# A change to a kernel

A Trainium2 kernel in raw Bass. Each change is traced through the code before it is run; then its result is given, and at the end why.

## The inputs

From the reference program:

~~~python
D_MODEL = 1024
BATCH = 1
SEQ = 256
DEPTH = 2
CHUNK = 64
POOL_WIDTH = D_MODEL // 4
POOL_WINDOWS = (2, 4, 8, 16)
POOL_GROUPS = len(POOL_WINDOWS)
POOL_GROUP_DIM = POOL_WIDTH // POOL_GROUPS
CONV_WIDTH = D_MODEL // 4
CONV_KERNEL = 31
ATTN_HEADS = 8
HEAD_DIM = 64
ATTN_WIDTH = ATTN_HEADS * HEAD_DIM
N_BRANCH = 3
Q_BLOCK = 128
D_FF = 2816
N_EXPERTS = 8
TOP_K = 2
D_FF_EXPERT = 3584
EPS = 1e-6
N_DENSE = (DEPTH + 1) // 2
N_MOE = DEPTH // 2
OFF_POOL = 0
OFF_CONV = OFF_POOL + POOL_WIDTH
OFF_Q = OFF_CONV + 2 * CONV_WIDTH
OFF_K = OFF_Q + ATTN_WIDTH
OFF_V = OFF_K + ATTN_WIDTH
OFF_F = OFF_V + ATTN_WIDTH
OFF_G = OFF_F + ATTN_HEADS
IN_COLS = OFF_G + N_BRANCH * D_MODEL
kernel_name = "hybrid_pool_conv_fox_moe_trunk"
_drawn_inputs = setup_inputs
def setup_inputs(seed: int = 0) -> dict:
    key = jax.random.key(seed)
    ks = jax.random.split(key, 32)
    L, D = DEPTH, D_MODEL
    nrm = lambda k, shape, fan_in: jax.random.normal(k, shape, jnp.float32) * (fan_in ** -0.5)
    gain = lambda k, shape: 1.0 + 0.05 * jax.random.normal(k, shape, jnp.float32)
    small = lambda k, shape: 0.02 * jax.random.normal(k, shape, jnp.float32)
    return {
        "x": jax.random.normal(ks[0], (BATCH, SEQ, D), jnp.float32),
        "g_mix": gain(ks[1], (L, D)),
        "w_in": nrm(ks[2], (L, D, IN_COLS), D),
        "b_gate": small(ks[3], (L, N_BRANCH * D)),
        "b_forget": jax.random.uniform(ks[4], (L, ATTN_HEADS), jnp.float32, 1.0, 6.0),
        "pool_w": nrm(ks[5], (L, POOL_GROUPS, POOL_GROUP_DIM, POOL_GROUP_DIM), POOL_GROUP_DIM),
        "pool_scale": gain(ks[6], (L, POOL_WIDTH)),
        "conv_w": nrm(ks[7], (L, CONV_KERNEL, CONV_WIDTH), CONV_KERNEL),
        "conv_b": small(ks[8], (L, CONV_WIDTH)),
        "conv_ln_g": gain(ks[9], (L, CONV_WIDTH)),
        "conv_ln_b": small(ks[10], (L, CONV_WIDTH)),
        "q_norm_g": gain(ks[11], (L, HEAD_DIM)),
        "k_norm_g": gain(ks[12], (L, HEAD_DIM)),
        "w_br_pool": nrm(ks[13], (L, POOL_WIDTH, D), POOL_WIDTH),
        "w_br_conv": nrm(ks[14], (L, CONV_WIDTH, D), CONV_WIDTH),
        "w_br_attn": nrm(ks[15], (L, ATTN_WIDTH, D), ATTN_WIDTH),
        "w_out": nrm(ks[16], (L, D, D), D),
        "g_ffn": gain(ks[17], (L, D)),
        "ffn_w1": nrm(ks[18], (N_DENSE, D, D_FF), D),
        "ffn_w3": nrm(ks[19], (N_DENSE, D, D_FF), D),
        "ffn_w2": nrm(ks[20], (N_DENSE, D_FF, D), D_FF),
        "router_w": nrm(ks[21], (N_MOE, D, N_EXPERTS), D),
        "exp_w1": nrm(ks[22], (N_MOE, N_EXPERTS, D, D_FF_EXPERT), D),
        "exp_w3": nrm(ks[23], (N_MOE, N_EXPERTS, D, D_FF_EXPERT), D),
        "exp_w2": nrm(ks[24], (N_MOE, N_EXPERTS, D_FF_EXPERT, D), D_FF_EXPERT),
    }
def setup_inputs(seed=0):
    import zlib
    import numpy as np
    out = dict(_drawn_inputs(seed))
    spreads = {}
    factors = {'b_gate': 2.678, 'conv_ln_b': 2.748, 'k_norm_g': 3.007}
    for name, (base, spread) in spreads.items():
        noise = np.random.default_rng([zlib.crc32(name.encode()), seed]).standard_normal(out[name].shape)
        drawn = base * np.exp(spread * noise) if base else spread * noise
        out[name] = __import__('jax').numpy.asarray(drawn.astype(out[name].dtype))
    for name, factor in factors.items():
        out[name] = (out[name] * factor).astype(out[name].dtype)
    return out
~~~

## The kernel

This version passes the check below. Parts that the changes do not touch are left out, as marked.

~~~python
from contextlib import ExitStack
import numpy as np
import concourse.bass as bass
from concourse import mybir
F32 = mybir.dt.float32
F32R = mybir.dt.float32r
I32 = mybir.dt.int32
U32 = mybir.dt.uint32
ALU = mybir.AluOpType
ACT = mybir.ActivationFunctionType
AX_X = mybir.AxisListType.X
P = 128
D = 1024
KC = D // P
S = 256
TT = S // P
# ... lines 17 to 47 left out
MOE0 = BASE[1] + MIX_PIECES
UNITS = 37
# ... lines 50 to 55 stand in the diff
HIGH_ORDER = {0: 1, 4: 2, 5: 3, 6: 4, 7: 5, 2: 6}
LOW_ORDER = {0: 1, 4: 2, 5: 3, 6: 4, 2: 5, 7: 6}
def pieces_of_mixer(l, w_in, w_br_pool, w_br_conv, w_br_attn, w_out):
    win = w_in[l].rearrange("(k p) n -> p k n", p=P)
    wout = w_out[l].rearrange("(k p) n -> p k n", p=P)
    attn = w_br_attn[l].rearrange("(k p) n -> p k n", p=P)
# ... lines 62 to 65 left out
    out += [(attn[:, :, 512 * i:512 * i + 512], 4) for i in range(2)]
# ... lines 67 to 69 left out
def trunk(nc, xt, consts, params, w_in, w_br_pool, w_br_conv, w_br_attn, w_out,
          ffn_w1, ffn_w3, ffn_w2, exp_w1, exp_w3, exp_w2, out):
    with ExitStack() as ctx:
        def sb(name, shape, dt=F32):
            return ctx.enter_context(nc.sbuf_tensor(name, shape, dt))
        def sem(name):
            return ctx.enter_context(nc.semaphore(name))
        bank = [ctx.enter_context(nc.psum_tensor(f"bank{i}", [P, 512], F32)) for i in range(8)]
# ... lines 78 to 80 left out
        xT = sb("xT", [P, KC, S])
# ... lines 82 to 86 left out
        rt = sb("rt", [P, 512])
        rinv = sb("rinv", [P, 512])
# ... lines 89 to 94 stand in the diff
                return mix.enter_context(nc.sbuf_tensor(name, shape, dt))
            fg = mb("fg", [P, 6, TT * HEADS])
            half = mb("half_bias", [P, 24])
            gate = mb("gate", [P, 24, S])
# ... lines 99 to 101 left out
            vt = mb("vt", [P, TT, 512])
# ... lines 103 to 106 left out
            prob = mb("prob", [P, 2, 384])
            probT = mb("probT", [P, 384])
# ... lines 109 to 114 stand in the diff
        pooled = gate[:, 16:18, :]
        zero = sb("zero", [P, 512], F32R)
# ... lines 117 to 124 left out
        xacc = sb("xacc", [P, TT, D])
# ... lines 126 to 136 left out
        cnt = sb("cnt", [P, 6, 8])
        over = sb("over", [P, EXTRA_JOBS, 8])
# ... lines 139 to 156 stand in the diff
        def A(l, i, n=1):
            return par[:, l, i:i + n]
        ident = C(C_IDENT)
        def fold(ap, k):
            return ap.rearrange("p (k n) -> p k n", k=k)
        def num(c, r):
            return c if isinstance(r, int) and r == 0 else r * RAW + c
        def unit_ready(eng, l, u):
            if UNIT_LAST[u]:
                eng.wait_ge(s["used"], BASE[l] + UNIT_PIECE[u] + 1)
            else:
# ... lines 168 to 174 stand in the diff
                eng.wait_ge(s["unit_used_dve"], len(DVE_UNITS) * (nn // 2) + DVE_UNITS.index(33 + m) + 1)
        def load_piece(sp, c, r, src, k):
            if not (isinstance(r, int) and c < RAW):
                sp.wait_ge(s["split_done"], num(c - RAW + 1, r))
            sp.dma_start(fold(raw[c % RAW][:], k), src).then_inc(raw_in[c % RAW], 16)
        def split_high(act, c, r=0):
            act.wait_ge(raw_in[c % RAW], 16 * (c // RAW + 1) if isinstance(r, int) else r * 16 + 16 * (c // RAW + 1))
            if not (isinstance(r, int) and c < SPLIT):
                act.wait_ge(s["used"], num(c - SPLIT + 1, r))
            nc.scalar.activation(wh[c % SPLIT][:], raw[c % RAW][:], ACT.Copy).then_inc(s["high_done"], 1)
        def split_low(dve, c, r=0):
            dve.wait_ge(s["high_done"], num(c + 1, r))
            nc.vector.tensor_tensor(wl[c % SPLIT][:], raw[c % RAW][:], wh[c % SPLIT][:].bitcast(F32),
                                    ALU.subtract).then_inc(s["split_done"], 1)
        def take_piece(pe, c, r=0, k=KC):
            pe.wait_ge(s["split_done"], num(c + 1, r))
            return fold(wh[c % SPLIT][:], k), fold(wl[c % SPLIT][:], k)
        def products(pe, dst, terms, start=True, stop=True):
            for i, (lh, ll, rh, rl) in enumerate(terms):
                pe.matmul(dst, lh, rh, start=start and i == 0, stop=False)
                pe.matmul(dst, lh, rl, start=False, stop=False)
                last = pe.matmul(dst, ll, rh, start=False, stop=stop and i == len(terms) - 1)
            return last
# ... lines 198 to 204 stand in the diff
            d2 = ffn_w2[0].rearrange("(b k p) n -> b p k n", p=P, k=2)
            for l in range(DEPTH):
                for n, (src, k) in enumerate(pieces_of_mixer(l, w_in, w_br_pool, w_br_conv, w_br_attn, w_out)):
                    load_piece(sp, BASE[l] + n, 0, src, k)
                    if l == 0 and n == 1:
                        sp.dma_start(cst[:], consts).then_inc(s["const_in"], 16)
                if l == 0:
                    load_piece(sp, DENSE0, 0, d1[:, :, 0:S], KC)
                    load_piece(sp, DENSE0 + 1, 0, d3[:, :, 0:S], KC)
                    with sp.Fori(0, (DENSE_BLOCKS - 1) // 2) as i:
                        for u in range(2):
                            c = DENSE0 + 2 + 3 * u
                            at = bass.ds(i * (2 * S) + (u + 1) * S, S)
                            load_piece(sp, c, i, d1[:, :, at], KC)
# ... lines 219 to 240 left out
            sp.wait_ge(s["jobs_ready"], 1)
# ... lines 242 to 244 left out
            sp.wait_ge(s["m_add"], njobs * 4 + 4)
            sp.dma_start(out.rearrange("b (t p) d -> p (b t) d", p=P), xacc[:]).then_inc(s["stored"], 16)
            sp.wait_ge(s["stored"], 16)
        @block.gpsimd
        def _(pool):
            for l in range(DEPTH):
                lf = fg[:, 5, :].rearrange("p (t h) -> p t h", t=TT)
                pool.wait_ge(s["decay_in"], l + 1)
                for h in range(HEADS):
                    if h >= 2:
                        pool.wait_ge(s["scores"], 8 * l + h - 1)
                    for k, (m, tile) in enumerate(((C_UPTO, 0), (C_UPTO, 1), (C_ONES, 0))):
                        nc.gpsimd.tensor_scalar(decay[:, h % 2, k, :], C(m), lf[:, tile, h:h + 1], None,
                                                ALU.mult).then_inc(s["decays"], 1)
# ... lines 259 to 264 stand in the diff
            def norm(nn):
                act.wait_ge(s["norm_stats"], nn + 1)
                nc.scalar.activation(rt[:, 0:S], bank[3][:, 0:S], ACT.Sqrt, bias=A(0, A_EPS),
                                     scale=1.0 / D).then_inc(s["norm_root"], 1)
                for g in range(4):
                    act.wait_ge(s["norm_h"], 8 * nn + 2 * g + 2)
                    nc.scalar.activation(hH[:, 2 * g:2 * g + 2, :], hf[:, 2 * g:2 * g + 2, :],
                                         ACT.Copy).then_inc(s["h_high_done"], 1)
            def mixer(l):
# ... lines 274 to 276 left out
                act.wait_ge(s["f_soft"], 2 * l + 1)
                nc.scalar.activation(fg[:, 2, :], fg[:, 1, :], ACT.Exp, scale=-1.0).then_inc(s["act_step"], 1)
                act.wait_ge(s["act_step"], 2 * l + 1)
                nc.scalar.activation(fg[:, 3, :], fg[:, 2, :], ACT.Ln, bias=C(C_ONES)[:, 0:1]).then_inc(s["act_step"], 1)
                def gate_out(u):
# ... lines 282 to 288 stand in the diff
                    act.wait_ge(s["merged"], 4 * l + m + 1)
                    nc.scalar.activation(hH[:, 2 * m:2 * m + 2, :], hf[:, 2 * m:2 * m + 2, :], ACT.Copy,
                                         scale=0.5).then_inc(s["merged_high"], 1)
                for n in range(3, MIX_PIECES):
                    if 16 <= n <= 23:
                        h = n - 16
                        act.wait_ge(s["prob_t"], 8 * l + h + 1)
                        if h:
                            act.wait_ge(s["pv"], 8 * l + h)
                        nc.scalar.activation(probT[:], bank[6][:, 0:384], ACT.Copy).then_inc(s["prob_t_out"], 1)
                    if 14 <= n <= 21:
                        h = n - 14
                        act.wait_ge(s["max_done"], 2 * (8 * l + h) + 2)
                        for t, (a, z) in enumerate(((0, 128), (128, 384))):
                            nc.scalar.activation(prob[:, h % 2, a:z], bank[4 + h % 2][:, a:z], ACT.Exp,
                                                 bias=negmax[:, h % 2, t:t + 1],
                                                 accum_out=psum_[:, h % 2, t:t + 1]).then_inc(s["exp_done"], 1)
                    if n == 13:
                        act.wait_ge(s["pooled_ready"], l + 1)
                        nc.scalar.activation(pooled, fold(bank[3][:], 2), ACT.Copy).then_inc(s["pool_in_ready"], 1)
                    if n == 15:
                        act.wait_ge(s["y_full"], 2 * l + 1)
# ... lines 311 to 318 stand in the diff
                    if n == 22:
                        act.wait_ge(s["ln_var"], l + 1)
                        nc.scalar.activation(rt[:, 0:S], bank[3][:, S:2 * S], ACT.Sqrt, bias=A(0, A_EPS),
                                             scale=1.0 / 256).then_inc(s["ln_root"], 1)
                    if n == 23:
                        act.wait_ge(s["ln_v"], 2 * l + 2)
                        nc.scalar.activation(cs[:], cv[:], ACT.Tanh, scale=0.5).then_inc(s["ln_th"], 1)
                    if n == 24:
                        act.wait_ge(s["y_full"], 2 * l + 2)
                        nc.scalar.activation(yH[:, 2:4, :], yf[:], ACT.Copy).then_inc(s["y_high_done"], 1)
                    if n == 27:
                        merged_high(2)
                        merged_high(3)
# ... lines 332 to 338 stand in the diff
                        nc.scalar.activation(cs[:].rearrange("p c t -> p (c t)"), bank[1][:], ACT.Tanh,
                                             scale=0.5).then_inc(s["unit_used_act"], 1)
                    if 6 <= n <= 9:
                        u = n - 4
                        act.wait_ge(s["qk_stats"], 4 * l + u - 1)
                        if u > P_Q:
                            act.wait_ge(s["unit_used_dve"], len(DVE_UNITS) * l + DVE_UNITS.index(u - 1) + 1)
                        q = u < P_K
                        nc.scalar.activation(rt[:], bank[6 + u % 2][:], ACT.Sqrt,
                                             bias=A(0, A_EPS64 if q else A_EPS),
                                             scale=1.0 if q else 1.0 / HD).then_inc(s["qk_root"], 1)
                    if 9 <= n <= 11:
# ... lines 351 to 359 stand in the diff
                squares(2 * l + 1, 0)
# ... lines 361 to 367 left out
            def dense():
                norm(1)
                def block_steps(par_, before):
                    act.wait_ge(s["used"], before * 3 + (DENSE0 + 2))
                    nc.scalar.activation(sl[:], bank[par_][:], ACT.Silu).then_inc(s["d_silu"], 1)
                    act.wait_ge(s["d_mult"], before + 1)
                    nc.scalar.activation(gH[:], gu[:], ACT.Copy).then_inc(s["d_high"], 1)
# ... lines 375 to 387 left out
            def experts():
                norm(3)
                for f in range(8):
                    act.wait_ge(s["fill"], f + 1)
                    dst = (htH if f < 4 else htL)[:, f % 4 // 2, 512 * (f % 2):512 * (f % 2) + 512]
# ... lines 393 to 398 stand in the diff
                    nc.scalar.activation(dst, fold(bank[GATHER_BANKS[g]][:], 4), ACT.Copy).then_inc(s["m_gout"], 1)
                def y_out(j):
                    act.wait_ge(s["m_zero"], 1)
                    act.wait_ge(s["used"], j * JOB_PIECES + MOE0)
                    for h in range(2):
                        nc.scalar.activation(ysb[:, 512 * h:512 * h + 512], bank[2 + h][:], ACT.Copy).then_inc(s["m_yout"], 1)
                def t_high(count):
                    act.wait_ge(s["m_t"], count)
                    nc.scalar.activation(gH[:], bank[4][:], ACT.Copy).then_inc(s["m_high"], 1)
                def silu(up_done):
                    act.wait_ge(s["used"], up_done)
# ... lines 410 to 414 left out
                with act.Fori(0, njobs) as j:
# ... lines 416 to 436 left out
                        gather_out(g, j * 4 + 4)
# ... lines 438 to 443 stand in the diff
            split_high(act, 1)
            act.wait_ge(s["par_in"], 16)
            for l in range(DEPTH):
                nc.scalar.activation(half[:], A(l, A_BGATE, 24), ACT.Copy, scale=0.5).then_inc(s["wf_high"], 1)
                nc.scalar.activation(wfH[:], A(l, A_WF, 256), ACT.Copy).then_inc(s["wf_high"], 1)
                if l == 0:
                    act.wait_ge(s["const_in"], 16)
# ... lines 451 to 453 left out
        def _(dve):
# ... lines 455 to 460 left out
            def norm(nn):
                dve.wait_ge(s["norm_root"], nn + 1)
                nc.vector.reciprocal(rinv[:, 0:S], rt[:, 0:S]).then_inc(s["norm_step"], 1)
# ... lines 464 to 476 left out
            def mixer(l):
# ... lines 478 to 490 left out
                nc.vector.tensor_scalar(fg[:, 4, :], fg[:, 0, :], 0.0, None, ALU.min).then_inc(s["f_soft"], 1)
                taps = [(c, k) for k in range(TAPS) for c in range(CONVC)]
                tapped = [0]
                def run_taps(n):
                    for c, k in taps[tapped[0]:tapped[0] + n]:
# ... lines 496 to 505 left out
                        else:
                            ins.then_inc(s["ln_taps"], 1)
                def head_max(h):
                    dve.wait_ge(s["scores"], 8 * l + h + 1)
                    for t, (a, z) in enumerate(((0, 128), (128, 384))):
                        nc.vector.tensor_reduce(negmax[:, h % 2, t:t + 1], bank[4 + h % 2][:, a:z], AX_X, ALU.max,
                                                negate=True).then_inc(s["max_done"], 1)
                def head_norm(h):
                    dve.wait_ge(s["exp_done"], 2 * (8 * l + h) + 2)
                    step(nc.vector.reciprocal(pinv[:, h % 2, :], psum_[:, h % 2, :]))
                    stepped()
                    for t, (a, z) in enumerate(((0, 128), (128, 384))):
                        nc.vector.tensor_scalar(prob[:, h % 2, a:z], prob[:, h % 2, a:z], pinv[:, h % 2, t:t + 1],
                                                None, ALU.mult).then_inc(s["prob_done"], 1)
                def branch(u):
                    br, m = divmod(u - 21, 4)
                    unit_ready(dve, l, u)
# ... lines 523 to 529 stand in the diff
                        dve.wait_ge(s["unit_used_dve"], len(DVE_UNITS) * l + DVE_UNITS.index(u) + 1)
                        ins = nc.vector.tensor_tensor(dst, dst, g, ALU.add)
                        if br == 2:
                            ins.then_inc(s["merged"], 1)
                        else:
                            step(ins)
                def residual(u):
# ... lines 537 to 543 stand in the diff
                        out=hL[:, 2 * m:2 * m + 2, :], in0=hf[:, 2 * m:2 * m + 2, :], scalar=0.5,
                        in1=hH[:, 2 * m:2 * m + 2, :].bitcast(F32), op0=ALU.mult,
                        op1=ALU.subtract).then_inc(s["merged_low"], 1)
                for n in range(3, MIX_PIECES):
# ... lines 548 to 557 left out
                    if n == 16:
                        dve.wait_ge(s["y_high_done"], 6 * l + 1)
                        nc.vector.tensor_tensor(yL[:, 0:2, :], yf[:], yH[:, 0:2, :].bitcast(F32),
                                                ALU.subtract).then_inc(s["y_low_done"], 1)
# ... lines 562 to 568 stand in the diff
                        for c in range(CONVC):
                            nc.vector.scalar_tensor_tensor(out=cv[:, c, :], in0=bank[3][:, 0:S], scalar=-1.0 / 256,
                                                           in1=cv[:, c, :], op0=ALU.mult, op1=ALU.add).then_inc(s["ln_zc"], 1)
                    if n == 22:
                        dve.wait_ge(s["ln_root"], l + 1)
                        step(nc.vector.reciprocal(rinv[:, 0:S], rt[:, 0:S]))
                        stepped()
                        for c in range(CONVC):
                            step(nc.vector.scalar_tensor_tensor(out=cv[:, c, :], in0=cv[:, c, :], scalar=A(l, A_LNG + c),
                                                                in1=rinv[:, 0:S], op0=ALU.mult, op1=ALU.mult))
                        stepped()
                        for c in range(CONVC):
                            nc.vector.tensor_scalar(cv[:, c, :], cv[:, c, :], A(l, A_LNB + c), None,
                                                    ALU.add).then_inc(s["ln_v"], 1)
# ... lines 583 to 602 left out
                    if n == 27:
                        branch(31)
                        branch(32)
                        merged_low(2)
                        merged_low(3)
                    split_low(dve, b + n)
                    if n == 4:
                        dve.wait_ge(s["unit_used_act"], len(ACT_UNITS) * l + 1)
                        step(nc.vector.tensor_scalar(cs[:], cs[:], 0.5, 0.5, ALU.mult, ALU.add))
                        stepped()
                        nc.vector.tensor_tensor(zp[:, :, PAD:], cs[:], fold(bank[0][:], 2),
                                                ALU.mult).then_inc(s["unit_used_dve"], 1)
                        dve.wait_ge(s["unit_used_dve"], len(DVE_UNITS) * l + 1)
                    if 6 <= n <= 9:
                        u = n - 4
                        dve.wait_ge(s["qk_root"], 4 * l + u - 1)
# ... lines 619 to 625 stand in the diff
                        dve.wait_ge(s["act_step"], 2 * l + 2)
                        nc.vector.tensor_tensor(fg[:, 5, :], fg[:, 4, :], fg[:, 3, :],
                                                ALU.subtract).then_inc(s["decay_in"], 1)
                    if n == 26:
                        merged_low(0)
                        merged_low(1)
# ... lines 632 to 641 left out
                dve.wait_ge(s["unit_used_dve"], len(DVE_UNITS) * (l + 1))
# ... lines 643 to 683 left out
                nc.vector.tensor_tensor(wt[:, 0, :], top[:, :, 1], top[:, :, 0], ALU.subtract).then_inc(s["r_lg"], 1)
# ... lines 685 to 692 left out
                nc.vector.tensor_tensor(sel, pick[:, 0], pick[:, 1], ALU.add).then_inc(s["r_pick"], 1)
# ... lines 694 to 739 left out
            def make_perm(q, dst, j):
                for t in range(TT):
                    nc.vector.tensor_scalar(dst[:, t, :], C(C_IOTA), jobs[:, 1, t, bass.ds(j, 1)], jobs[:, q, t, bass.ds(j, 1)],
                                            ALU.is_equal, ALU.mult).then_inc(s["m_perm"], 1)
            def add_rows(count):
                for q, b in enumerate((4, 7, 5, 6)):
                    dve.wait_ge(s["m_comb"], count + q + 1)
                    dst = xacc[:, q // 2, 512 * (q % 2):512 * (q % 2) + 512]
                    nc.vector.tensor_tensor(dst, dst, bank[b][:], ALU.add).then_inc(s["m_add"], 1)
            def experts():
                norm(3)
                nc.vector.memset(zero[:].bitcast(F32), 0.0).then_inc(s["zeros"], 1)
# ... lines 752 to 763 stand in the diff
                    dve.wait_ge(s["used"], up_done)
                    dve.wait_ge(s["m_silu"], count)
# ... lines 766 to 769 left out
                with dve.Fori(0, njobs) as j:
# ... lines 771 to 779 left out
                    with dve.Fori(0, EXP_BLOCKS - 1) as i:
# ... lines 781 to 786 left out
                        mult(r + 2, r * RAW + (MOE0 + 8))
                        split_low(dve, c + 10, r)
# ... lines 789 to 799 stand in the diff
                mixer(l)
                dense() if l == 0 else experts()
        @block.tensor
        def _(pe):
# ... lines 804 to 809 left out
            def small_h(dst, at, nn):
                terms = []
                for k in range(KC):
# ... lines 813 to 815 left out
                    ins = products(pe, dst, terms, start=k == 0, stop=k == KC - 1)
                ins.then_inc(s["f_raw"], 1)
            def small_turn(b, at, count, name):
                pe.wait_ge(s["f_copied"], count)
                for t in range(TT):
# ... lines 821 to 829 stand in the diff
                for m in range(2):
                    if m and between:
                        between()
                    c0 = columns + m * P
# ... lines 834 to 840 stand in the diff
            def mixer(l):
# ... lines 842 to 844 left out
                def q_k_stats(u):
                    if l == 0 and u == P_Q:
                        pe.wait_ge(s["const_in"], 16)
                    pe.wait_ge(s["qk_sq"], 4 * l + u - 1)
                    pe.matmul(bank[6 + u % 2][:], C(C_HALVES), qsq[:, u % 2, :], start=True, stop=True).then_inc(s["qk_stats"], 1)
                def pool_means():
                    pe.wait_ge(s["unit_used_act"], len(ACT_UNITS) * l + 4)
                    pe.wait_ge(s["f_soft"], 2 * l + 2)
# ... lines 853 to 870 left out
                def head_scores(h):
                    pe.wait_ge(s["decays"], 3 * (8 * l + h) + 3)
                    if h >= 2:
                        pe.wait_ge(s["exp_done"], 2 * (8 * l + h - 2) + 2)
                    B = bank[4 + h % 2]
                    rows = slice(64 * (h % 2), 64 * (h % 2) + 64)
# ... lines 877 to 883 left out
                    pe.matmul(B[:, 256:384], ident, C(C_MASK), start=False, stop=True).then_inc(s["scores"], 1)
                def head_turn(h):
                    pe.wait_ge(s["prob_done"], 2 * (8 * l + h) + 2)
                    if h >= 1:
                        pe.wait_ge(s["prob_t_out"], 8 * l + h)
                    for t in range(3):
                        ins = pe.transpose(bank[6][:, t * P:t * P + P], prob[:, h % 2, t * P:t * P + P], ident)
                    ins.then_inc(s["prob_t"], 1)
# ... lines 892 to 898 stand in the diff
                    pe.matmul(bank[7][rows, P:S], vt[:, 1, v], probT[:, S:S + P], start=False,
                              stop=True).then_inc(s["pv"], 1)
                for n in range(P_BRPOOL):
                    H, L = take_piece(pe, b + n)
                    if n in (P_V, P_V + 1, P_POOL):
                        bank_free(l, n)
# ... lines 905 to 911 stand in the diff
                    else:
                        channel_unit(l, n, H, L, hH, hL, 0, (lambda: q_k_stats(n - 1)) if 3 <= n <= 5 else None)
                    if n == 0:
                        if l == 0:
                            pe.wait_ge(s["const_in"], 16)
                        small_turn(3, S, l + 1, "f_logits")
# ... lines 918 to 921 left out
                    if n == 15:
                        pe.wait_ge(s["y_full"], 2 * l + 1)
                        pe.wait_ge(s["ln_taps"], 2 * l + 2)
# ... lines 925 to 935 left out
                for n in range(P_BRPOOL, P_OUT):
                    first, K, units = {P_BRPOOL: (0, 2, 4), P_BRCONV: (2, 2, 4), P_BRATTN: (4, 4, 2), P_BRATTN + 1: (4, 4, 2)}[n]
                    need = {P_BRPOOL: LOW_ORDER[0], P_BRCONV: LOW_ORDER[2], P_BRATTN: 6, P_BRATTN + 1: 6}[n]
                    pe.wait_ge(s["y_low_done"], 6 * l + need)
                    H, L = take_piece(pe, b + n, 0, K)
                    for m in range(units):
                        channel_unit(l, u, H, L, yH[:, first:first + K, :], yL[:, first:first + K, :], 256 * m)
                        u += 1
                for n in range(P_OUT, MIX_PIECES):
                    def part_ready(k):
                        if k % 2 == 0:
                            pe.wait_ge(s["merged_low"], 4 * l + k // 2 + 1)
# ... lines 948 to 952 left out
                norm_stats(2 * l + 1, 3)
# ... lines 954 to 962 stand in the diff
                        for k in range(KC):
                            if first and m == 0 and k % 2 == 0:
                                pe.wait_ge(s["h_low_done"], 4 + k // 2 + 1)
                            ins = products(pe, bank[b][:, m * S:m * S + S], [
                                (H[:, k, m * P:m * P + P], L[:, k, m * P:m * P + P], hH[:, k, :], hL[:, k, :])],
                                start=k == 0, stop=k == KC - 1)
                    ins.then_inc(s["used"], 1)
                def down(c, r, count, stop=False):
                    H, L = take_piece(pe, c, r, 2)
                    pe.wait_ge(s["d_low"], count)
                    for m in range(KC):
                        ins = products(pe, bank[4 + m // 2][:, (m % 2) * S:(m % 2) * S + S], [
# ... lines 975 to 978 left out
                            ins.then_inc(s["d_y"], 1)
# ... lines 980 to 985 stand in the diff
                        up(c, i, 1 - u)
# ... lines 987 to 991 left out
            def experts():
                small_h(bank[7][:, S:2 * S], 64, 3)
                for f in range(12):
                    src = (hH, hL, xT)[f // 4]
                    if f >= 7:
                        pe.wait_ge(s["fill_act"], f - 6)
# ... lines 998 to 1003 left out
                    ins.then_inc(s["fill"], 1)
# ... lines 1005 to 1011 left out
                def gather(g):
                    src = htH if g < 2 else htL
                    for k in range(4):
                        ch = 4 * (g % 2) + k
                        for t in range(TT):
                            ins = pe.matmul(bank[GATHER_BANKS[g]][:, k * P:k * P + P], src[:, t, ch * P:ch * P + P],
                                            perm[:, t, :], start=t == 0, stop=t == TT - 1)
                    ins.then_inc(s["m_gather"], 1)
                def up(c, r, b):
                    for half_ in range(2):
# ... lines 1022 to 1025 left out
                        ins.then_inc(s["used"], 1)
# ... lines 1027 to 1031 left out
                def down(c, r, count, stop=False):
                    pe.wait_ge(s["m_low"], count)
                    for half_ in range(2):
                        H, L = take_piece(pe, c + half_, r, 2)
                        for n in range(2):
                            ins = products(pe, bank[2 + n][:], [
# ... lines 1038 to 1040 left out
                        ins.then_inc(s["used"], 1)
                def combine(count):
                    for q, b in enumerate((4, 7, 5, 6)):
# ... lines 1044 to 1058 stand in the diff
                    r0, c = j * EXP_BLOCKS, MOE0
                    pe.wait_ge(s["m_gout"], j * 4 + 4)
# ... lines 1061 to 1065 left out
                    zero_bank(2)
                    zero_bank(3)
# ... lines 1068 to 1078 left out
                    for g in range(4):
                        gather(g)
# ... lines 1081 to 1083 left out
                    ins.then_inc(s["m_permt"], 1)
                    down(c + JOB_PIECES - 2, r0, j * EXP_BLOCKS + EXP_BLOCKS, stop=True)
# ... lines 1086 to 1092 stand in the diff
                mixer(l)
                dense() if l == 0 else experts()
# ... lines 1095 to 1149 left out
~~~

## The check

Each version is built for the chip and then run in the instruction-level simulator with its race detector on. The run must end, and the outputs must be finite and agree with the reference within bounds. A version can fail by a data race, a semaphore race, a deadlock, NaN or inf, wrong values, a read of memory that it has not written, or a refusal by the build. The simulator fills memory that was never written with NaN and refuses most reads of bytes that still belong to an earlier tile.

## Change 1, to the kernel above

~~~diff
--- before.py
+++ after.py
@@ -50,6 +50,8 @@
 ACT_UNITS = [1, 6, 7, 8] + list(range(9, 21))
 DVE_UNITS = [0, 2, 3, 4, 5] + list(range(21, 37))
 UNIT_PIECE = list(range(21)) + [21] * 4 + [22] * 4 + [23] * 2 + [24] * 2 + list(range(25, 29))
+UNIT_BANK = [0, 1, 2, 4, 5, 0, 1, 2, 5] + [u % 3 for u in range(9, UNITS)]
+UNIT_BEFORE = [max((v for v in range(u) if UNIT_BANK[v] == UNIT_BANK[u]), default=None) for u in range(UNITS)]
 UNIT_LAST = [u + 1 == UNITS or UNIT_PIECE[u + 1] != UNIT_PIECE[u] for u in range(UNITS)]
 PARTS = UNIT_LAST.count(False)
 GATHER_BANKS = (5, 6, 7, 0)
@@ -89,6 +91,7 @@
         wfH = sb("wf_high", [P, 256], F32R)
         wfL = sb("wf_low", [P, 256], F32R)
         ones = sb("ones", [P, P])
+        warm = sb("warm", [P, 1])
         f8 = rinv[0:8, S:2 * S]
         with ExitStack() as mix:
             def mb(name, shape, dt=F32):
@@ -109,6 +112,7 @@
             yH = mb("y_high", [P, 8, S], F32R)
             yL = mb("y_low", [P, 8, S], F32R)
         yf = cs
+        attn = rt[:, S:2 * S], rinv[:, S:2 * S]
         qk = hf
         qsq = gate[:, 20:24, :].rearrange("p a b -> p (a b)").rearrange("p (u n) -> p u n", u=2)
         pt_ = gate[:, 18:20, :]
@@ -139,18 +143,19 @@
         jobs = sb("jobs", [P, 3, TT, 12])
         jobf = sb("jobf", [P, 16])
         jobi = sb("jobi", [P, 16], I32)
-        names = """const_in x_in high_done split_done used
+        names = """const_in high_done split_done used
             squares norm_stats norm_root norm_h h_high_done h_low_done norm_step
-            f_logits f_soft decay_in decays unit_part ln_taps unit_used_act unit_used_dve conv_sig z_ready
+            f_logits f_soft decay_in decays unit_part ln_taps unit_used_act unit_used_dve
             qk_sq qk_stats qk_root qk_ready v_ready pool_stats pool_in_ready pooled_ready pool_lin
             y_full y_high_done y_low_done ln_mean ln_zc ln_sq ln_var ln_root ln_v ln_th
-            scores max_done exp_done prob_done prob_t prob_t_out pv merged merged_high merged_low
+            scores max_done exp_done prob_done prob_t prob_t_out pv values_copied merged merged_high merged_low
             dve_step act_step wf_high wf_low zeros par_in tables ones_set f_raw f_copied d_y
             d_silu d_mult d_high d_low d_res
-            r_logits r_lg r_exp r_pick r_rank r_tables fill fill_act fill_dve
+            r_logits r_lg r_exp r_pick r_rank r_tables fill fill_act
             m_zero m_silu m_mult m_t m_high m_low m_yout m_gather m_gout m_perm m_permt m_ptout
             m_comb m_add jobs_ready stored""".split()
         s = {n: sem(n) for n in names}
+        x_in = [sem(f"x_in{m}") for m in range(4)]
         raw_in = [sem(f"raw_in{i}") for i in range(RAW)]
         def C(i, n=1):
             return cst[:, i:i + n, :].rearrange("p a b -> p (a b)")
@@ -168,7 +173,7 @@
                 eng.wait_ge(s["unit_part"], PARTS * l + UNIT_LAST[:u + 1].count(False))
         def x_ready(eng, nn, m):
             if nn == 0:
-                eng.wait_ge(s["x_in"], 16)
+                eng.wait_ge(x_in[m], 16)
             elif nn == 2:
                 eng.wait_ge(s["d_res"], m + 1)
             else:
@@ -198,7 +203,8 @@
         block = ctx.enter_context(nc.Block())
         @block.sync
         def _(sp):
-            sp.dma_start(xT[:], xt).then_inc(s["x_in"], 16)
+            for m in range(4):
+                sp.dma_start(xT[:, 2 * m:2 * m + 2, :], xt[:, 2 * m:2 * m + 2, :]).then_inc(x_in[m], 16)
             sp.dma_start(par[:], params).then_inc(s["par_in"], 16)
             d1 = ffn_w1[0].rearrange("(k p) n -> p k n", p=P)
             d3 = ffn_w3[0].rearrange("(k p) n -> p k n", p=P)
@@ -259,6 +265,8 @@
         @block.scalar
         def _(act):
             def squares(nn, m):
+                if m == 0:
+                    nc.scalar.activation(warm[:], warm[:], ACT.Sqrt)
                 x_ready(act, nn, m)
                 nc.scalar.activation(hf[:, 2 * m:2 * m + 2, :], xT[:, 2 * m:2 * m + 2, :],
                                      ACT.Square).then_inc(s["squares"], 1)
@@ -282,7 +290,7 @@
                     unit_ready(act, l, u)
                     for m in range(2):
                         g = 2 * (u - P_GATE) + m
-                        ins = nc.scalar.activation(gate[:, g, :], bank[u % 3][:, m * S:m * S + S], ACT.Tanh,
+                        ins = nc.scalar.activation(gate[:, g, :], bank[UNIT_BANK[u]][:, m * S:m * S + S], ACT.Tanh,
                                                    bias=half[:, g:g + 1], scale=0.5)
                     ins.then_inc(s["unit_used_act"], 1)
                 def merged_high(m):
@@ -311,8 +319,8 @@
                         nc.scalar.activation(yH[:, 0:2, :], yf[:], ACT.Copy).then_inc(s["y_high_done"], 1)
                     if n >= 18 and n <= 24 and n % 2 == 0:
                         c = (n - 18) // 2
-                        act.wait_ge(s["pv"], 8 * l + 2 * c + 2)
-                        nc.scalar.activation(yH[:, 4 + c, :], bank[7][:, 0:S], ACT.Copy).then_inc(s["y_high_done"], 1)
+                        act.wait_ge(s["values_copied"], 4 * l + c + 1)
+                        nc.scalar.activation(yH[:, 4 + c, :], attn[c % 2], ACT.Copy).then_inc(s["y_high_done"], 1)
                     if n == 20:
                         act.wait_ge(s["ln_zc"], 2 * l + 2)
                         nc.scalar.activation(cs[:], cv[:], ACT.Square).then_inc(s["ln_sq"], 1)
@@ -332,7 +340,7 @@
                     if 5 <= n <= 8:
                         u = n - 3
                         unit_ready(act, l, u)
-                        nc.scalar.activation(qsq[:, u % 2, :], bank[u % 3][:], ACT.Square).then_inc(s["qk_sq"], 1)
+                        nc.scalar.activation(qsq[:, u % 2, :], bank[UNIT_BANK[u]][:], ACT.Square).then_inc(s["qk_sq"], 1)
                     split_high(act, b + n)
                     if n == 4:
                         unit_ready(act, l, 1)
@@ -351,9 +359,15 @@
                         u = n - 3
                         unit_ready(act, l, u)
                         dst = pt_ if u == P_POOL else vt[:, :, 256 * (u - P_V):256 * (u - P_V) + 256]
-                        nc.scalar.activation(dst, fold(bank[u % 3][:], 2), ACT.Copy).then_inc(s["unit_used_act"], 1)
+                        nc.scalar.activation(dst, fold(bank[UNIT_BANK[u]][:], 2), ACT.Copy).then_inc(s["unit_used_act"], 1)
                     if 12 <= n <= 23:
                         gate_out(n - 3)
+                    if n >= 17 and n <= 23 and n % 2 == 1:
+                        c = (n - 17) // 2
+                        act.wait_ge(s["pv"], 8 * l + 2 * c + 2)
+                        if c >= 2:
+                            act.wait_ge(s["y_low_done"], 6 * l + LOW_ORDER[4 + c - 2])
+                        nc.scalar.activation(attn[c % 2], bank[7][:, 0:S], ACT.Copy).then_inc(s["values_copied"], 1)
                     if n == 26:
                         merged_high(0)
                         merged_high(1)
@@ -393,6 +407,10 @@
                     nc.scalar.activation(dst, bank[f % 7][:], ACT.Copy).then_inc(s["fill_act"], 1)
                 act.wait_ge(s["r_lg"], 1)
                 nc.scalar.activation(wt[:, 1, :], wt[:, 0, :], ACT.Exp).then_inc(s["r_exp"], 1)
+                for f in range(8, 12):
+                    act.wait_ge(s["fill"], f + 1)
+                    dst = xacc[:, f % 4 // 2, 512 * (f % 2):512 * (f % 2) + 512]
+                    nc.scalar.activation(dst, bank[f % 7][:], ACT.Copy).then_inc(s["fill_act"], 1)
                 def gather_out(g, count):
                     act.wait_ge(s["m_gather"], count + g + 1)
                     dst = (hgH if g < 2 else hgL)[:, 4 * (g % 2):4 * (g % 2) + 4, :]
@@ -438,6 +456,7 @@
                     act.wait_ge(s["m_permt"], j + 1)
                     nc.scalar.activation(permT[:], bank[1][:, 0:S], ACT.Copy).then_inc(s["m_ptout"], 1)
                 y_out(njobs)
+            act.wait_ge(s["ones_set"], 1)
             for m in range(4):
                 squares(0, m)
             split_high(act, 0)
@@ -523,7 +542,7 @@
                     dst = hf[:, 2 * m:2 * m + 2, :]
                     g = gate[:, 8 * br + 2 * m:8 * br + 2 * m + 2, :]
                     to = dst if br == 0 else g
-                    ins = nc.vector.scalar_tensor_tensor(out=to, in0=g, scalar=1.0, in1=fold(bank[u % 3][:], 2),
+                    ins = nc.vector.scalar_tensor_tensor(out=to, in0=g, scalar=1.0, in1=fold(bank[UNIT_BANK[u]][:], 2),
                                                          op0=ALU.add, op1=ALU.mult)
                     ins.then_inc(s["unit_used_dve"], 1)
                     if br:
@@ -537,7 +556,7 @@
                     m = u - 33
                     unit_ready(dve, l, u)
                     nc.vector.tensor_tensor(xT[:, 2 * m:2 * m + 2, :], xT[:, 2 * m:2 * m + 2, :],
-                                            fold(bank[u % 3][:], 2), ALU.add).then_inc(s["unit_used_dve"], 1)
+                                            fold(bank[UNIT_BANK[u]][:], 2), ALU.add).then_inc(s["unit_used_dve"], 1)
                 def merged_low(m):
                     dve.wait_ge(s["merged_high"], 4 * l + m + 1)
                     nc.vector.scalar_tensor_tensor(
@@ -562,7 +581,7 @@
                     if n >= 19 and n <= 25 and n % 2 == 1:
                         c = (n - 19) // 2
                         dve.wait_ge(s["y_high_done"], 6 * l + HIGH_ORDER[4 + c])
-                        nc.vector.tensor_tensor(yL[:, 4 + c, :], bank[7][:, 0:S], yH[:, 4 + c, :].bitcast(F32),
+                        nc.vector.tensor_tensor(yL[:, 4 + c, :], attn[c % 2], yH[:, 4 + c, :].bitcast(F32),
                                                 ALU.subtract).then_inc(s["y_low_done"], 1)
                     if n == 19:
                         dve.wait_ge(s["ln_mean"], l + 1)
@@ -619,7 +638,7 @@
                         step(nc.vector.reciprocal(rinv[:], rt[:]))
                         stepped()
                         nc.vector.scalar_tensor_tensor(
-                            out=qk[:, 2 * (u - 2):2 * (u - 2) + 2, :], in0=fold(bank[u % 3][:], 2),
+                            out=qk[:, 2 * (u - 2):2 * (u - 2) + 2, :], in0=fold(bank[UNIT_BANK[u]][:], 2),
                             scalar=A(l, A_QG if u < P_K else A_KG), in1=fold(rinv[:], 2),
                             op0=ALU.mult, op1=ALU.mult).then_inc(s["unit_used_dve"], 1)
                     if n == 7:
@@ -752,12 +771,7 @@
                 nc.vector.memset(permT[:], 0.0).then_inc(s["m_ptout"], 1)
                 route()
                 stepped()
-                for f in range(8, 12):
-                    dve.wait_ge(s["fill"], f + 1)
-                    g = f - 8
-                    nc.vector.tensor_copy(xacc[:, g // 2, 512 * (g % 2):512 * (g % 2) + 512],
-                                          bank[f % 7][:]).then_inc(s["fill_dve"], 1)
-                dve.wait_ge(s["fill_dve"], 4)
+                dve.wait_ge(s["fill_act"], 12)
                 dve.wait_ge(s["jobs_ready"], 1)
                 njobs = dve.value_load(jobi[0:1, 12:13], min_val=EXPERTS, max_val=EXPERTS + EXTRA_JOBS)
                 def mult(count, up_done):
@@ -789,11 +803,13 @@
                         split_low(dve, c + 11, r)
                     t_low(j * EXP_BLOCKS + EXP_BLOCKS)
                 add_rows(njobs * 4)
+            nc.vector.memset(warm[:], 1.0).then_inc(s["ones_set"], 1)
             nc.vector.memset(ones[:], 1.0).then_inc(s["ones_set"], 1)
             split_low(dve, 0)
             split_low(dve, 1)
             dve.wait_ge(s["par_in"], 16)
-            dve.wait_ge(s["x_in"], 16)
+            for m in range(4):
+                dve.wait_ge(x_in[m], 16)
             for l in range(DEPTH):
                 dve.wait_ge(s["wf_high"], 2 * l + 2)
                 nc.vector.tensor_tensor(wfL[:], A(l, A_WF, 256), wfH[:].bitcast(F32), ALU.subtract).then_inc(s["wf_low"], 1)
@@ -821,9 +837,10 @@
                     ins = pe.transpose(bank[b][:, at + 8 * t:at + 8 * t + 8], f8[:, t * P:t * P + P], C(C_IDENT)[0:8, 0:8])
                 ins.then_inc(s[name], 1)
             def bank_free(l, u):
-                if u >= 3:
-                    who, name = (ACT_UNITS, "unit_used_act") if u - 3 in ACT_UNITS else (DVE_UNITS, "unit_used_dve")
-                    pe.wait_ge(s[name], len(who) * l + who.index(u - 3) + 1)
+                v = UNIT_BEFORE[u]
+                if v is not None:
+                    who, name = (ACT_UNITS, "unit_used_act") if v in ACT_UNITS else (DVE_UNITS, "unit_used_dve")
+                    pe.wait_ge(s[name], len(who) * l + who.index(v) + 1)
             def channel_unit(l, u, H, L, act_h, act_l, columns, between=None, before=None):
                 bank_free(l, u)
                 K = H.shape[1]
@@ -834,7 +851,7 @@
                     for k in range(K):
                         if before and m == 0:
                             before(k)
-                        ins = products(pe, bank[u % 3][:, m * S:m * S + S], [
+                        ins = products(pe, bank[UNIT_BANK[u]][:, m * S:m * S + S], [
                             (H[:, k, c0:c0 + P], L[:, k, c0:c0 + P], act_h[:, k, :], act_l[:, k, :])],
                             start=k == 0, stop=k == K - 1)
                 ins.then_inc(s["used" if UNIT_LAST[u] else "unit_part"], 1)
@@ -892,7 +909,7 @@
                 def head_values(h):
                     pe.wait_ge(s["prob_t_out"], 8 * l + h + 1)
                     if h >= 2 and h % 2 == 0:
-                        pe.wait_ge(s["y_low_done"], 6 * l + LOW_ORDER[4 + h // 2 - 1])
+                        pe.wait_ge(s["values_copied"], 4 * l + h // 2)
                     rows = slice(64 * (h % 2), 64 * (h % 2) + 64)
                     v = slice(HD * h, HD * h + HD)
                     pe.matmul(bank[7][rows, 0:S], vt[:, 0, v], probT[:, 0:S], start=True, stop=False)
@@ -905,7 +922,7 @@
                         for t in range(TT):
                             if t and n == P_V:
                                 q_k_stats(n - 1)
-                            ins = products(pe, bank[n % 3][:, t * 256:t * 256 + 256], [
+                            ins = products(pe, bank[UNIT_BANK[n]][:, t * 256:t * 256 + 256], [
                                 (hH[:, k, t * P:t * P + P], hL[:, k, t * P:t * P + P], H[:, k, :], L[:, k, :])
                                 for k in range(KC)])
                         ins.then_inc(s["used"], 1)
@@ -954,9 +971,6 @@
             def zero_bank(b):
                 return pe.matmul(bank[b][:], zero[:, 0:P], zero[:], start=True, stop=False)
             def dense():
-                pe.wait_ge(s["zeros"], 1)
-                for m in range(4):
-                    zero_bank(4 + m)
                 def up(c, r, b, first=False):
                     H, L = take_piece(pe, c, r)
                     for m in range(2):
@@ -980,6 +994,9 @@
                     ins.then_inc(s["used"], 1)
                 up(DENSE0, 0, 0, first=True)
                 up(DENSE0 + 1, 0, 2)
+                pe.wait_ge(s["zeros"], 1)
+                for m in range(4):
+                    zero_bank(4 + m)
                 with pe.Fori(0, (DENSE_BLOCKS - 1) // 2) as i:
                     for u in range(2):
                         c = DENSE0 + 2 + 3 * u
@@ -1044,15 +1061,15 @@
                         ins = pe.matmul(bank[b][:], permT[:, (q // 2) * P:(q // 2) * P + P],
                                         ysb[:, 512 * (q % 2):512 * (q % 2) + 512], start=True, stop=True)
                         ins.then_inc(s["m_comb"], 1)
+                pe.wait_ge(s["fill_act"], 8)
                 pe.wait_ge(s["m_perm"], 2)
+                for g in range(4):
+                    gather(g)
                 pe.wait_ge(s["zeros"], 2)
-                pe.wait_ge(s["fill_act"], 8)
-                pe.wait_ge(s["fill_dve"], 4)
+                pe.wait_ge(s["fill_act"], 12)
                 for n in range(2):
                     ins = pe.matmul(bank[2 + n][:], zero[:, 0:P], zero[:], start=True, stop=True)
                 ins.then_inc(s["m_zero"], 1)
-                for g in range(4):
-                    gather(g)
                 pe.wait_ge(s["jobs_ready"], 1)
                 njobs = pe.value_load(jobi[0:1, 12:13], min_val=EXPERTS, max_val=EXPERTS + EXTRA_JOBS)
                 with pe.Fori(0, njobs) as j:
@@ -1086,7 +1103,7 @@
                 pe.wait_ge(s["m_yout"], njobs * 2 + 2)
                 pe.wait_ge(s["m_ptout"], njobs + 1)
                 combine(njobs * 4)
-            pe.wait_ge(s["ones_set"], 1)
+            pe.wait_ge(s["ones_set"], 2)
             for m in range(4):
                 norm_stats(0, m)
             for l in range(DEPTH):
~~~

### Trace

1. Hunks in order.
- UNIT_BANK and UNIT_BEFORE: units 0..8 take banks 0,1,2,4,5,0,1,2,5; later units take u % 3.
- `warm` [P,1]; `attn` aliases `rt[:, S:2S]` and `rinv[:, S:2S]`.
- Names: `values_copied` and four `x_in` in; `x_in`, `conv_sig`, `z_ready`, `fill_dve` out.
- `x_ready`, the xT load in four DMAs, `squares` with a Sqrt on `warm`.
- gate, qsq, vt, branch, residual and qk index UNIT_BANK.
- Bank 7 is copied to `attn` at odd n 17..23; yH and yL read `attn`; `head_values` waits `values_copied`.
- Fills 8..11 move from DVE to ACT.
- `ones_set` now counts 2; the DVE waits for all four `x_in`.
- `bank_free` follows UNIT_BEFORE; dense `zero_bank` moves later; the first gathers move before the bank 2/3 zeroing.

2. UNIT_BEFORE by hand: 0..4 give None; 5→0, 6→1, 7→2, 8→4, 9→5, 10→6, 11→7, 12→9, then u-3. Unit 5 in bank 0 waits `unit_used_dve` 20l+1, raised by the zp product that reads `bank[0]`. Unit 6 waits ACT count 1, the Tanh on `bank[1]`. Unit 7 waits DVE count 2; the ACT Square on bank 2 precedes it through qk_sq, qk_stats, qk_root. Unit 8 waits DVE count 4, the qk product of unit 4. Each final reader of a bank is the unit named.

3. Does None leave units 3 and 4 unguarded in layer 1? Banks 4 and 5 were dense accumulators. Their reader raises `d_res`; `x_ready` at nn == 2 makes the squares wait for it, and the PE's norm statistics follow the squares. Layer 1 units come after that. In layer 0 nothing earlier used them.

4. Can head scores collide with units 3, 4 or 8 in `bank[4 + h % 2]`? Unit 9 on the PE waits DVE count 5, so units 3 and 4 are read by then. Unit 8 in bank 5 is read by ACT at n = 11. `pool_means` waits ACT count 4, which is exactly unit 8, and `bank_free(12)` waits ACT count 5. Head 1 therefore is safe if issued after either. ACT n = 13 waits `pooled_ready`, so `pool_means` is done by PE n = 12; ACT wants head 1 maxima only at n = 15. The loop lines placing `head_scores` are left out; the printed lines show no early issue.

5. Could the looser bank waits hang or overtake something else? Unit 8 now needs DVE n = 8 instead of n = 9; unit 9 needs DVE n = 9, which follows `split_low` of piece 9. None needs a piece later than its own. qsq slots: Square of u = 4 at ACT n = 7 follows the Sqrt of u = 2 at n = 6, which waited for qk_stats. Weight slots still go by `used`.

6. `attn` slots. c = 0: ACT n = 17 waits pv 8l+2, copies to the rt half, `values_copied` 4l+1; n = 18 waits that and writes yH, y_high 2; DVE n = 19 waits HIGH_ORDER[4] = 2 and raises y_low 2. c = 2 at n = 21 waits LOW_ORDER[4] = 2 before reusing slot 0. c = 1 and 3 at n = 19 and 23 use the rinv half and y_low 3. So both readers finish before an overwrite.

7. Do other users touch those halves? Norm and conv LN use `[:, 0:S]`. The full-width qk Sqrt and reciprocal end by n = 9, and pv depends on the PE's wait for DVE count 5. `f8` is rinv[0:8, S:2S]; its transpose in the mixer is at PE n = 0, before n = 19, and the router's use comes after the branch units waited y_low 6. In layer 1 the forget logits come after dense. Disjoint in time.

8. Deadlock around pv? ACT n = 17 already copied probT for head 1 at its top, so heads 0 and 1 can finish. At n = 18 the old code waited pv 8l+2 before `split_high` 18 anyway; the new wait stands after `split_high` 17 and adds at most its position ahead of the prob_t wait. At n = 23 head 7's probT comes earlier in that same trip. `head_values(2)` waits `values_copied` 1 and also needs probT from n = 18, which comes later on ACT. `head_values(6)` waits 3, raised at n = 21, while its probT comes at n = 22. The y_low 2 needed at n = 21 stands at DVE n = 19, fed by ACT n = 18. No cycle.

9. bank 7 now has ACT as its only reader of head values. Even heads from 2 on wait for the copy; dense `zero_bank(7)` and `small_h` come after y_low 6, which implies all four copies.

10. `warm`: DVE memset raises ones_set 1, ACT waits 1, so the Sqrt reads 1.0. Repeated Sqrts carry no increment, but later ACT increments on a strict FIFO queue come back through `norm_stats` waits before the next one. PE waits 2, and both memsets are on the DVE in order, so `ones` is written.

11. xT pieces: slice m has its own semaphore at 16, so no shared DMA count. Square of m reads columns 2m..2m+2, the slice loaded. DVE waits all four.

12. Fills. PE fill f ≥ 7 waits fill_act f-6; f = 11 needs 5, reached before ACT's `r_lg` wait, so the PE's fill loop never waits for the later fills. ACT 8..11 read banks 1,2,3,4 into the same xacc slices. Route ran formerly with those banks still full, so its banks were already apart. DVE waits fill_act 12 before adding to xacc.

13. Gathers write banks 5,6,7,0. fill_act 8 covers f = 5, 6 and f = 7 in bank 0, and the ht sources; m_perm 2 comes from DVE inside route, after its last read of bank 7. ACT may still be copying banks 1..4, which are disjoint. Zeroing banks 2 and 3 waits 12, covering f = 9, 10. The removed `fill_dve` waits are replaced by that 12.

14. Dense: `up` writes banks 0 and 2 before the zeroing. Residual readers of these banks finish before norm(1), hence before `h_low_done`. The zeroing of 4..7 still precedes the loop that calls `down`.

15. Weighing: the riskiest new access is unit 8 in bank 5 against head 1, closed by `pool_means` or `bank_free(12)`, with the issue place unseen. The next is `attn` reuse, closed by the LOW_ORDER wait. No fault follows from the printed lines; the forecast is a pass.

Verdict before the run: it passes the check (chance of passing: 82 in 100).

### Result

The version passed the check.

## Why change 1 passed

A near version failed with a data race:

~~~text
PsumBankConflict: PSUM bank conflict (core 0): PE WRITE(bank7) and the earlier Activation READ(bank7) both use PSUM bank 7, partitions 0-31, and nothing orders them: the earlier instruction is Activation instruction #72 and engine PE is only synchronized with Activation instructions through #69.
Prior Instruction I-658 : ACT Activation wait:S[pv]>=2 out=[dt.float32r@y_high_set+1024:[[2048, 128], [1, 256]]] in=[dt.float32@bank7_set:[[512, 128], [1, 256]], 0, 1, 0] func=ActivationFunctionType.Copy  update:S[y_high_done]++1
[cut]
~~~

From that version to this one (the hunks that bear on the fault; one other is left out):

~~~diff
--- before.py
+++ after.py
@@ -113,4 +113,5 @@
             yL = mb("y_low", [P, 8, S], F32R)
         yf = cs
+        attn = rt[:, S:2 * S], rinv[:, S:2 * S]
         qk = hf
         qsq = gate[:, 20:24, :].rearrange("p a b -> p (a b)").rearrange("p (u n) -> p u n", u=2)
@@ -319,6 +320,6 @@
                     if n >= 18 and n <= 24 and n % 2 == 0:
                         c = (n - 18) // 2
-                        act.wait_ge(s["pv"], 8 * l + 2 * c + 2)
-                        nc.scalar.activation(yH[:, 4 + c, :], bank[7][:, S * (c % 2):S * (c % 2) + S], ACT.Copy).then_inc(s["y_high_done"], 1)
+                        act.wait_ge(s["values_copied"], 4 * l + c + 1)
+                        nc.scalar.activation(yH[:, 4 + c, :], attn[c % 2], ACT.Copy).then_inc(s["y_high_done"], 1)
                     if n == 20:
                         act.wait_ge(s["ln_zc"], 2 * l + 2)
@@ -362,4 +363,10 @@
                     if 12 <= n <= 23:
                         gate_out(n - 3)
+                    if n >= 17 and n <= 23 and n % 2 == 1:
+                        c = (n - 17) // 2
+                        act.wait_ge(s["pv"], 8 * l + 2 * c + 2)
+                        if c >= 2:
+                            act.wait_ge(s["y_low_done"], 6 * l + LOW_ORDER[4 + c - 2])
+                        nc.scalar.activation(attn[c % 2], bank[7][:, 0:S], ACT.Copy).then_inc(s["values_copied"], 1)
                     if n == 26:
                         merged_high(0)
@@ -575,5 +582,5 @@
                         c = (n - 19) // 2
                         dve.wait_ge(s["y_high_done"], 6 * l + HIGH_ORDER[4 + c])
-                        nc.vector.tensor_tensor(yL[:, 4 + c, :], bank[7][:, S * (c % 2):S * (c % 2) + S], yH[:, 4 + c, :].bitcast(F32),
+                        nc.vector.tensor_tensor(yL[:, 4 + c, :], attn[c % 2], yH[:, 4 + c, :].bitcast(F32),
                                                 ALU.subtract).then_inc(s["y_low_done"], 1)
                     if n == 19:
@@ -902,11 +909,10 @@
                 def head_values(h):
                     pe.wait_ge(s["prob_t_out"], 8 * l + h + 1)
-                    if h >= 4 and h % 2 == 0:
-                        pe.wait_ge(s["y_low_done"], 6 * l + LOW_ORDER[4 + h // 2 - 2])
-                    c0 = S * (h // 2 % 2)
+                    if h >= 2 and h % 2 == 0:
+                        pe.wait_ge(s["values_copied"], 4 * l + h // 2)
                     rows = slice(64 * (h % 2), 64 * (h % 2) + 64)
                     v = slice(HD * h, HD * h + HD)
-                    pe.matmul(bank[7][rows, c0:c0 + S], vt[:, 0, v], probT[:, 0:S], start=True, stop=False)
-                    pe.matmul(bank[7][rows, c0 + P:c0 + S], vt[:, 1, v], probT[:, S:S + P], start=False,
+                    pe.matmul(bank[7][rows, 0:S], vt[:, 0, v], probT[:, 0:S], start=True, stop=False)
+                    pe.matmul(bank[7][rows, P:S], vt[:, 1, v], probT[:, S:S + P], start=False,
                               stop=True).then_inc(s["pv"], 1)
                 for n in range(P_BRPOOL):
~~~

The riskiest place is `bank[7]`, where the PE writes each head pair's values. It holds because ACT alone reads them: `nc.scalar.activation(attn[c % 2], bank[7][:, 0:S], ACT.Copy)` raises `values_copied`, and `head_values(h)` for even h >= 2 waits for `4 * l + h // 2`. The yH and yL reads then use `attn`, and slot reuse waits on `LOW_ORDER[4 + c - 2]`.

The near version alternated two halves of `bank[7]` and waited only for `h >= 4`. So head 2 waited for `prob_t_out` alone before writing columns S to 2S, while ACT's yH copy read columns 0 to S. The message's yH offset 1024 is index 4, so c = 0. At n = 18 ACT issues the head-2 probT copy, two Exps, then the yH copy; that fits a PE synchronized with Activation instructions only through #69 against the read at #72. The PE write is head 2's, most likely its first matmul: the message names partitions 0-31, which are an even head's rows, and heads 4 and 6 wait for `y_low_done`. The DVE read of the bank was unguarded for head 2 as well (not run as a reported fault).

The rule is the PSUM skill page's, and the message applies it: two engines may not be in one bank and 32-partition quadrant at once, even at disjoint columns. In the kernel before the change, `head_values` protected one half with a `y_low_done` wait at every even h >= 2.

On a chip. No chip run of this version is shown, and a pass in the simulator leaves that open.

The trace in hindsight. The deciding steps are 6, 8 and 9: the copy, its slot reuse, the absence of a cycle, and ACT as the only reader of `bank[7]`'s head values. One number is false. Step 2: "waits `unit_used_dve` 20l+1"; `DVE_UNITS` has 5 + 16 = 21 entries, so it is 21l+1, and the conclusion stands.

Step 4 rested on left-out lines for where `head_scores` and `pool_means` are issued, and steps 3, 7 and 14 partly on unprinted dense and router lines. The pass settles these doubts for the simulator only.

To carry over. When a PSUM bank is split into column halves or its readers move, check that each write to any column waits for every other engine's last read of that bank and quadrant; a copy out with its own semaphore closes it only if all later readers use the copy and its slot reuse is guarded.
